# A change to a kernel

A Trainium2 kernel in raw Bass. Each change is traced through the code before it is run; then its result is given, and at the end why.

## The inputs

From the reference program:

~~~python
D_MODEL = 1024
BATCH = 1
SEQ = 512
DEPTH = 2
DEC_BATCH = 8
DEC_SEQ = 16
PAST_LEN = 256
CHUNK = 64
Q_BLOCK = 128
N_A = DEPTH // 2
N_B = DEPTH - N_A
SB_HEADS = 16
SB_HEAD_DIM = D_MODEL // SB_HEADS
SB_WIDTH = SB_HEADS * SB_HEAD_DIM
DA_HEADS = 8
DA_HEAD_DIM = D_MODEL // (2 * DA_HEADS)
DA_V_DIM = 2 * DA_HEAD_DIM
DA_WIDTH = DA_HEADS * DA_V_DIM
DA_QK_WIDTH = DA_HEADS * 2 * DA_HEAD_DIM
ROT_DIM = DA_HEAD_DIM // 4
ROPE_THETA = 500000.0
NORM_EPS = 1e-6
MASK_VALUE = -1e30
kernel_name = "yoco_stickbreak_diffattn_stream_step"
_drawn_inputs = setup_inputs
def setup_inputs(seed: int = 0) -> dict:
    key = jax.random.key(seed)
    ks = jax.random.split(key, 32)
    f32 = jnp.float32
    D = D_MODEL
    sd = D ** -0.5
    def nrm(k, shape, s=1.0):
        return jax.random.normal(k, shape, f32) * s
    def gain(k, shape):
        return 1.0 + 0.05 * jax.random.normal(k, shape, f32)
    return {
        "x_prompt": nrm(ks[0], (BATCH, SEQ, D)),
        "x_sample": nrm(ks[1], (DEC_BATCH, DEC_SEQ, D)),
        "c_prompt": nrm(ks[2], (BATCH, D)),
        "c_sample": nrm(ks[3], (DEC_BATCH, D)),
        "cache_a_k": nrm(ks[4], (N_A, DEC_BATCH, PAST_LEN, SB_HEADS, SB_HEAD_DIM)),
        "cache_a_v": nrm(ks[5], (N_A, DEC_BATCH, PAST_LEN, SB_HEADS, SB_HEAD_DIM)),
        "cache_b_k": nrm(ks[6], (DEC_BATCH, PAST_LEN, DA_HEADS, 2, DA_HEAD_DIM)),
        "cache_b_v": nrm(ks[7], (DEC_BATCH, PAST_LEN, DA_HEADS, DA_V_DIM)),
        "ln_pre_a": gain(ks[8], (N_A, D)),
        "ln_post_a": gain(ks[9], (N_A, D)),
        "mod_w_a": nrm(ks[10], (N_A, D, 3 * D), sd),
        "mod_b_a": nrm(ks[11], (N_A, 3 * D), 0.02),
        "w_in_a": nrm(ks[12], (N_A, D, 4 * SB_WIDTH), sd),
        "w_out_a": nrm(ks[13], (N_A, SB_WIDTH, D), SB_WIDTH ** -0.5),
        "ln_kv": gain(ks[14], (D,)),
        "mod_w_kv": nrm(ks[15], (D, 2 * D), sd),
        "mod_b_kv": nrm(ks[16], (2 * D,), 0.02),
        "w_kv_b": nrm(ks[17], (D, DA_QK_WIDTH + DA_WIDTH), sd),
        "ln_pre_b": gain(ks[18], (N_B, D)),
        "ln_post_b": gain(ks[19], (N_B, D)),
        "mod_w_b": nrm(ks[20], (N_B, D, 3 * D), sd),
        "mod_b_b": nrm(ks[21], (N_B, 3 * D), 0.02),
        "w_in_b": nrm(ks[22], (N_B, D, DA_QK_WIDTH + DA_WIDTH), sd),
        "w_out_b": nrm(ks[23], (N_B, DA_WIDTH, D), DA_WIDTH ** -0.5),
        "lambda_q1": nrm(ks[24], (N_B, DA_HEAD_DIM), 0.1),
        "lambda_k1": nrm(ks[25], (N_B, DA_HEAD_DIM), 0.1),
        "lambda_q2": nrm(ks[26], (N_B, DA_HEAD_DIM), 0.1),
        "lambda_k2": nrm(ks[27], (N_B, DA_HEAD_DIM), 0.1),
        "subln_b": gain(ks[28], (N_B, DA_V_DIM)),
    }
def setup_inputs(seed=0):
    import zlib
    import numpy as np
    out = dict(_drawn_inputs(seed))
    spreads = {}
    factors = {'mod_b_kv': 2.701, 'lambda_q1': 5.746, 'lambda_k1': 8.0}
    for name, (base, spread) in spreads.items():
        noise = np.random.default_rng([zlib.crc32(name.encode()), seed]).standard_normal(out[name].shape)
        drawn = base * np.exp(spread * noise) if base else spread * noise
        out[name] = __import__('jax').numpy.asarray(drawn.astype(out[name].dtype))
    for name, factor in factors.items():
        out[name] = (out[name] * factor).astype(out[name].dtype)
    return out
~~~

## The kernel

This version passes the check below. Parts that the changes do not touch are left out, as marked.

~~~python
import math
from contextlib import ExitStack
import numpy as np
import concourse.bass as bass
from concourse import mybir
from concourse.alu_op_type import AluOpType as ALU
F32 = mybir.dt.float32
BF16 = mybir.dt.bfloat16
F32R = mybir.dt.float32r
ACT = mybir.ActivationFunctionType
AX = mybir.AxisListType
P = 128
D = 1024
KT = D // P
SEQ = 512
NT = SEQ // P
NSEQ = 8
NEW = 16
TT = NT + 1
TOK = TT * P
PAST = 256
PK = PAST // P
KEYS = PAST + NEW
PAIRS = 8
HD = 64
NC = 512
ROWS = 1 + NSEQ
SCALE = HD ** -0.5
EPS = 1e-6
# ... lines 30 to 33 left out
HEAD = 8
# ... lines 35 to 65 left out
def build(nc, i, o):
    ctx = ExitStack()
    with ctx:
        def sb(name, shape, dt=F32):
            return ctx.enter_context(nc.sbuf_tensor(name, shape, dt))
        def sem(name):
            return ctx.enter_context(nc.semaphore(name))
# ... lines 73 to 78 left out
        X, RA, RB, RC, RD, KN = (region(20) for _ in range(6))
# ... lines 80 to 86 left out
        def cut(r, a, /, **dims):
            names = " ".join(dims)
            return sub(r, a, math.prod(dims.values())).rearrange(f"p ({names}) -> p {names}", **dims)
        hhl = sb("h_parts", [P, 2, KT, TOK], F32R)
        whl = sb("w_parts", [P, 2, 2, 2 * NC], F32R)
        hhi, hlo = hhl[:, 0], hhl[:, 1]
# ... lines 93 to 97 left out
        const = sb("const", [P, C_N])
        ident = const[:, C_ID:C_ID + P]
        maskf = cut(WR, 12, n=3 * P + NEW)
        maskb = sb("maskb", [P, 2 * P + NEW + P], BF16)
        mask_sb, mask_da = maskb[:, 0:P], maskb[:, P:2 * P]
        mask_new, identb = maskb[:, 2 * P:2 * P + NEW], maskb[:, 2 * P + NEW:]
        lnT = sb("lnT", [P, 3, KT])
        biasT = sb("biasT", [P, 6, KT])
        ss = sb("ss", [P, 2 * TT])
        rstd = sb("rstd", [P, 2 * TT])
        small = sb("small", [P, 64])
        ysq = sb("ysq", [P, 2, TT])
# ... lines 110 to 115 stand in the diff
        lamv = cut(RH, 1.5, a=4, d=HD)
        gvec = [[sub(X, 8 * l + 4 * b, D) for b in range(2)] for l in range(2)]
        def msum(m):
            return sub(RH, 3, NC) if m % 2 == 0 else sub(RC, 16, NC) if m < 4 else sub(X, 16, NC)
        xh, h32a = tok(KN), feat(RB)
        kT, qT, gT, v, knat, qnat = feat(RA), feat(RB), feat(RC), tok(RD), tok(KN), tok(RC)
        xh2, hkv32, hb32 = tok(RC), feat(RD), feat(RB)
        kbT, qbT, vb, kbn, qbn, obuf = feat(RA), feat(RB), tok(RD), tok(KN), tok(X), tok(X)
        ysb = tok(KN)
        junk = [sub(RH, 2 * b, NC) for b in range(2)]
        qz = cut(WR, 8, b=2, h=2, n=NC)
        AT = cut(KN, 0, h=2, j=NT, q=NC)
# ... lines 128 to 132 left out
        vnew = [sub(KN, 16, D), sub(RD, 16, D)]
        ktc = [cut(X, 8.5 * b, k=PAIRS, n=KEYS) for b in range(2)]
        qb = cut(X, 17, k=PAIRS, n=32)
        sbeta, sstay, sex = (cut(WR, 8 + 2.25 * b, g=2, n=KEYS) for b in range(3))
        sAT = cut(RH, 0, g=2, k=3, n=P)
        kcb = [cut(WR, 0, k=PK, n=D), cut(RD, 0, k=PK, n=D)]
        vcb = [kbT[:, 4 * b:4 * b + 4, 0:SEQ].rearrange("p (k c) n -> p k c n", c=2) for b in range(2)]
        vnewb = [qbT[:, 2 * b:2 * b + 2, 0:SEQ] for b in range(2)]
        ktcb = [cut(KN, 8.5 * b, k=PAIRS, n=KEYS) for b in range(2)]
        qbb = cut(KN, 17, k=PAIRS, n=32)
        WTW = P + NEW
# ... lines 144 to 150 stand in the diff
            "av": i["cache_a_v"].rearrange("a s (k p) h d -> (a s) p k (h d)", p=P),
            "bk": i["cache_b_k"].rearrange("s (k p) h c d -> s p k (h c d)", p=P),
            "bv": i["cache_b_v"].rearrange("s (k p) h d -> s p k (h d)", p=P),
        }
        out_p = {
# ... lines 156 to 175 left out
        chunks = [("ak", wa, 2), ("ak", wa, 3), ("av", wa, 4), ("av", wa, 5), ("aq", wa, 0), ("aq", wa, 1),
# ... lines 177 to 179 left out
        SL = 4
        A0, YA, B0, YB = 0, 6, 8, 14
        dst_of = {"ak": knat, "av": v, "aq": qnat, "bk": kbn, "bv": vb, "bq": qbn}
        freed, count = {}, {"act": 0, "dve": 0}
        for ci, (kind, _, _) in enumerate(chunks):
# ... lines 185 to 203 left out
        s_const, s_mask, s_x, s_c, s_vec = sem("const_in"), sem("mask_in"), sem("x_in"), sem("c_in"), sem("vectors_in")
        s_maskb, s_silu_c, s_cz, s_lam, s_lamx, s_sub = (sem(n) for n in (
            "masks_cast", "silu_c", "c_zeroed", "lambda_dots", "lambda_exp", "subln_scaled"))
        s_gb, s_first = sem("gate_vectors_in"), [sem(f"first_in{n}") for n in range(4)]
        s_w, s_mw = [sem(f"weights_in{b}") for b in range(2)], [sem(f"mod_weights_in{b}") for b in range(2)]
        s_whi, s_wlo, s_wu = sem("w_high"), sem("w_low"), sem("w_slot_used")
        s_mu, s_macc, s_msum, s_mout, s_mdone = (sem(n) for n in (
            "mod_slot_used", "mod_first_summed", "mod_partial_read", "mod_out", "mod_read"))
        s_dve = sem("dve_chain")
        s_ss, s_var, s_sqrt, s_rstd, s_xh, s_xhA = (sem(n) for n in (
            "squares_summed", "variance", "sqrt_done", "rstd_ready", "normed_dve", "normed_act"))
# ... lines 215 to 221 stand in the diff
            "y_variance", "y_sqrt", "x_updated", "x_back", "x_spilled"))
        s_gact, s_gate = sem("gate_silu"), sem("gated")
        s_zero = sem("zeroed")
        s_gw = [[sem(f"g_weights_in{l}{b}") for b in range(2)] for l in "ab"]
        s_ghi, s_glo, s_g, s_gr = ([sem(f"g_{n}_{l}") for l in "ab"] for n in ("w_high", "w_low", "projected", "read"))
        a_qz, a_vst, a_z, a_sig, a_ex, a_mul, a_t, a_at, a_av, a_or = (sem("a_" + n) for n in (
            "q_staged", "v_staged", "z_ready", "sigmoids", "scanned", "a_ready", "t_ready", "at_ready", "o_ready", "o_read"))
        c_kt, c_krA, c_krV, c_q, c_z, c_sig, c_ex, c_mul, c_t, c_at, c_av, c_or = (sem("c_" + n) for n in (
            "k_transposed", "k_read_act", "k_read_dve", "q_staged", "z_ready", "sigmoids", "scanned",
            "a_ready", "t_ready", "at_ready", "o_ready", "o_read"))
        c_k, c_v, c_vn = ([sem(f"c_{n}_in{b}") for b in range(2)] for n in ("k", "v", "vnew"))
        b_qz, b_s, b_mx, b_nb, b_p, b_rc, b_c1, b_w, b_t, b_wt, b_o, b_or = (sem("b_" + n) for n in (
            "q_staged", "s_ready", "max", "neg_max", "p_ready", "reciprocal", "coefficient", "w_ready", "t_ready",
            "wt_ready", "o_ready", "o_read"))
        (d_kt, d_krA, d_krV, d_q, d_s, d_mx, d_nb, d_p, d_rc, d_rs, d_cm, d_wt, d_wtr, d_o, d_or) = (
            sem("d_" + n) for n in ("k_transposed", "k_read_act", "k_read_dve", "q_staged", "s_ready",
                                    "max", "neg_max", "p_ready", "reciprocal", "row_scale", "combiner", "wt_ready",
                                    "wt_read", "o_ready", "o_read"))
        d_k, d_v, d_vn, d_out = ([sem(f"d_{n}{b}") for b in range(2)] for n in ("k_in", "v_in", "vnew_in", "o_out"))
        s_osq, s_oss, s_ov, s_osr, s_og, s_oin, s_out = (sem(n) for n in (
            "o_squares", "o_sums", "o_var", "o_sqrt", "o_scaled", "o_sample_in", "y_stored"))
        def wait_slot_used(eng, n):
            ci, s = divmod(n, SL)
            if s == SL - 1:
                eng.wait_ge(s_pj, TT * (ci + 1))
            else:
                eng.wait_ge(s_wu, (SL - 1) * ci + s + 1)
        def wait_read(eng, ci, t):
            for e, v_ in freed[ci, t]:
                eng.wait_ge({"act": s_pjA, "dve": s_pjV}[e], v_)
        def wait_chunk_read(eng, ci):
            for t in (TT - 2, TT - 1):
                wait_read(eng, ci, t)
        ALL = [("s", 0), ("s", 1)] + [("p", k) for k in range(KT)]
# ... lines 256 to 260 left out
        tr_of, uses = {}, []
        for st, groups, banks in STAGES:
# ... lines 263 to 271 left out
        def wait_tr_read(eng, n):
            for e in uses[n][0]:
                eng.wait_ge({"act": s_trA, "dve": s_trV}[e], tr_done(n, e))
        def wait_group_read(eng, st, grp):
            wait_tr_read(eng, next(n for n, g in tr_of[st] if g == grp))
        def wait_stage_read(eng, st):
            n = tr_of[st][-1][0]
            for e, s_ in (("act", s_trA), ("dve", s_trV)):
                if tr_done(n, e):
                    eng.wait_ge(s_, tr_done(n, e))
        def tr_dst(dst, grp):
            kind, k = grp
            return dst[:, k, 0:SEQ] if kind == "p" else dst[:, 4 * k:4 * k + 4, SEQ:TOK]
        def tr_bank(n, grp):
            b = ps[uses[n][1]]
            return b[:, :] if grp[0] == "p" else b[:, :].rearrange("p (a n) -> p a n", a=4)
        beside = {}
        for k, idx in ((0, 5), (0, 6), (1, 7), (1, 8), (2, 9)):
            beside.setdefault((A0, k), []).append(("xa", idx))
            beside.setdefault((B0, k), []).append(("xb", idx))
        for idx in range(len(ALL)):
            beside.setdefault((A0 + 2, idx + 1) if idx < 7 else (A0 + 3, idx - 6), []).append(("ka", idx))
            beside.setdefault((YB - 2, idx // 2), []).append(("kb", idx))
        for idx in range(len(HALVES[0])):
            beside.setdefault((YA - 1, idx + 1), []).append(("q1a", idx))
            beside.setdefault((YB - 1, idx + 3), []).append(("q1b", idx))
        H_BASE = {"xa": 0, "ya": KT, "kv": 2 * KT, "b": 3 * KT, "yb": 4 * KT}
        h_src = {"xa": h32a, "ya": feat(RB), "kv": hkv32, "b": hb32, "yb": gT}
        def split_ready(eng, name, k):
            if name in ("xa", "kv"):
                st = "xa" if name == "xa" else "xb"
                wait_group_read(eng, st, ("p", k))
                wait_group_read(eng, st, ("s", k // 4))
            elif name == "ya":
                eng.wait_ge(s_gate, k + 1)
            elif name == "b":
# ... lines 308 to 314 stand in the diff
        def beside_slot(n):
            return [g for k in (2 * (n % SL), 2 * (n % SL) + 1) for g in beside.get((n // SL, k), []) if g[0] in tr_out]
        block = ctx.enter_context(nc.Block())
        @block.sync
        def _(sp):
# ... lines 320 to 327 left out
            sp.dma_start(subs[:, :], i["subln_b"].rearrange("a (n b) -> (a n) b", b=1)).then_inc(s_vec, 16)
# ... lines 329 to 332 left out
            def load(n):
                ci, s = divmod(n, SL)
                if n >= 2:
                    sp.wait_ge(s_wlo, n - 1)
# ... lines 337 to 342 left out
            for l, (bias, ln) in enumerate(((i["mod_b_a"], i["ln_post_a"]), (i["mod_b_b"], i["ln_post_b"]))):
                sp.dma_start(gvec[l][0], bias[0, 2 * D:3 * D].partition_broadcast(P)).then_inc(s_gb, 16)
# ... lines 345 to 444 left out
        def _(pool):
# ... lines 446 to 478 left out
            with pool.Fori(0, PAIRS // 2) as it:
                for b in range(2):
# ... lines 481 to 483 left out
                    nc.gpsimd.tensor_copy(vst[:, b], v[:, 0:NT, bass.ts(p, P)]).then_inc(a_vst, 1)
# ... lines 485 to 499 left out
            with pool.Fori(0, PAIRS // 2) as it:
                for b in range(2):
                    stage_q(it * 2 + b, b, qbT, b_qz, b_s, NT)
            pool.wait_ge(b_or, HEAD + NT * PAIRS)
            zero(qbb)
            zero(swT[:, :, P:WTW])
            with pool.Fori(0, NSEQ // 2) as it:
                for b in range(2):
# ... lines 508 to 514 stand in the diff
            nc.scalar.activation(cT[:, :, 0:ROWS], cin, ACT.Silu).then_inc(s_silu_c, 1)
            act.wait_ge(s_lam, 1)
            nc.scalar.activation(small[:, 2:4], small[:, 0:2], ACT.Exp).then_inc(s_lamx, 1)
            def square_sums(stage, dst, ready):
                for t in range(TT):
                    ready(t)
                    nc.scalar.activation(dst[:, t, :], x[:, t, :], ACT.Square,
                                         accum_out=ss[:, TT * stage + t:TT * stage + t + 1]).then_inc(s_ss, 1)
                act.wait_ge(s_var, stage + 1)
                nc.scalar.activation(ss[:, TT * stage:TT * (stage + 1)], ss[:, TT * stage:TT * (stage + 1)],
                                     ACT.Sqrt).then_inc(s_sqrt, 1)
                act.wait_ge(s_rstd, stage + 1)
                for t in NORM_ACT:
                    nc.scalar.activation(dst[:, t, :], x[:, t, :], ACT.Copy, scale=rstd[:, TT * stage + t:TT * stage + t + 1])\
                        .then_inc(s_xhA, 1)
            def w_high(n):
                if n >= SL * len(chunks):
                    return
                act.wait_ge(s_w[n % 2], 16 * (n // 2 + 1))
                if n >= 2:
                    wait_slot_used(act, n - 2)
# ... lines 536 to 542 stand in the diff
                    for e, v_ in freed[ci, t]:
                        if e != "act":
                            continue
                        act.wait_ge(s_pj, TT * ci + t + 1)
                        if kind[0] == "y":
                            act.wait_ge(s_pjA, v_ - 1)
                            nc.scalar.activation(junk[t % 2], ps[t][:, :], ACT.Square,
                                                 accum_out=ysq[:, c, t:t + 1]).then_inc(s_pjA, 1)
                        else:
                            nc.scalar.activation(dst_of[kind][:, t, NC * (c % 2):NC * (c % 2 + 1)], ps[t][:, :],
                                                 ACT.Copy).then_inc(s_pjA, 1)
            def read_group(stage, idx, dst):
                n, grp = tr_of[stage][idx]
                if "act" in uses[n][0]:
                    act.wait_ge(s_tr, n + 1)
                    nc.scalar.activation(tr_dst(dst, grp), tr_bank(n, grp), ACT.Copy).then_inc(s_trA, 1)
            def stream(c0, c1, split=1):
                for n in range(SL * c0, SL * c1):
                    if SL * c0 + split <= n + 1 < SL * c1:
                        w_high(n + 1)
                    for stage, idx in beside_slot(n):
                        read_group(stage, idx, tr_out[stage])
                    if n % SL == SL - 1:
                        read(n // SL)
                    if n // SL == 11:
                        for k in range(2 * (n % SL), 2 * (n % SL) + 2):
                            h_high("b", k)
# ... lines 570 to 577 left out
            def modulate(stage, name, dst, vs):
                for idx, (n, (kind, k)) in enumerate(tr_of[stage]):
                    if "act" in uses[n][0]:
                        act.wait_ge(s_tr, n + 1)
# ... lines 582 to 685 left out
            def exps(p, u):
# ... lines 687 to 689 left out
                for c in range(2):
                    nc.scalar.activation(pr[:, u % 2, c, 0:w], ps[2 * (u % 2) + c][:, 0:w], ACT.Exp,
                                         bias=small[:, 16 + 4 * u + c:17 + 4 * u + c], scale=SCALE,
                                         accum_out=small[:, 32 + 4 * u + c:33 + 4 * u + c]).then_inc(b_p, 1)
            def read_wt(p, u):
# ... lines 695 to 697 left out
                nc.scalar.activation(wT[:, u % 2, 0:w], ps[4 + u % 2][:, 0:w], ACT.Copy).then_inc(b_wt, 1)
            def read_o(p, u):
                act.wait_ge(b_o, p * NT + (HEAD + u + 1))
                nc.scalar.activation(obuf[:, NT - 1 - u, bass.ts(p, P)], ps[6][:, 0:P], ACT.Copy,
                                     scale=small[:, 34 + 4 * u:35 + 4 * u]).then_inc(b_or, 1)
# ... lines 703 to 719 left out
            with act.Fori(0, PAIRS // 2 - 1) as it:
                for b in range(2):
                    pair_b(it * 2 + b, b, True)
            pair_b(PAIRS - 2, 0, True)
            pair_b(PAIRS - 1, 1, False)
            def exps_s(s):
                for g in range(2):
                    act.wait_ge(d_nb, s * 2 + (HEAD + g + 1))
# ... lines 728 to 734 stand in the diff
                act.wait_ge(d_o, s + HEAD)
                nc.scalar.activation(swT[:, 0:2, 0:P], ps[4][:, 0:2 * P].rearrange("p (k n) -> p k n", k=2), ACT.Copy)
# ... lines 737 to 742 stand in the diff
            act.wait_ge(b_or, HEAD + NT * PAIRS)
            act.wait_ge(b_w, HEAD + NT * PAIRS)
            read_k(ktcb, d_kt, d_krA, 0, 0)
# ... lines 746 to 772 stand in the diff
            chain = [0]
            def link(ins):
                chain[0] += 1
# ... lines 776 to 782 stand in the diff
                a, b = TT * stage, TT * (stage + 1)
                dve.wait_ge(s_ss, b)
                nc.vector.tensor_scalar(ss[:, a:b], ss[:, a:b], 1.0 / D, EPS, ALU.mult, ALU.add).then_inc(s_var, 1)
                dve.wait_ge(s_sqrt, stage + 1)
                nc.vector.reciprocal(rstd[:, a:b], ss[:, a:b]).then_inc(s_rstd, 1)
                dve.wait_ge(s_rstd, stage + 1)
                for t in NORM_DVE:
                    nc.vector.tensor_scalar(dst[:, t, :], x[:, t, :], rstd[:, a + t:a + t + 1], None, ALU.mult)\
# ... lines 791 to 799 left out
            def finish_task(n):
# ... lines 801 to 803 left out
                if c < 4:
# ... lines 805 to 809 left out
                    if vi % 2 == 0:
                        nc.vector.tensor_tensor(dst, src, bias, ALU.add).then_inc(s_mdone, 1)
                    else:
# ... lines 813 to 815 left out
                        nc.vector.tensor_tensor(dst, dst, ln, ALU.mult).then_inc(s_mdone, 1)
                else:
                    layer = 0 if group == "a" else 1
                    half = slice(NC * (c - 4), NC * (c - 3))
                    dve.wait_ge(s_gb, 64)
                    dst = G[layer][:, r, half]
                    link(nc.vector.tensor_tensor(dst, ps[7][:, :], gvec[layer][0][:, half], ALU.add))
                    nc.vector.tensor_tensor(dst, dst, gvec[layer][1][:, half], ALU.mult).then_inc(s_mdone, 1)
            def w_low(n):
                if n >= SL * len(chunks):
                    return
                dve.wait_ge(s_whi, n + 1)
                nc.vector.tensor_tensor(whl[:, n % 2, 1, :], wraw[n % 2], whl[:, n % 2, 0, :].bitcast(F32), ALU.subtract)\
# ... lines 829 to 835 stand in the diff
                for t in range(TT):
                    for e, v_ in freed[ci, t]:
                        if e != "dve":
                            continue
                        dve.wait_ge(s_pj, TT * ci + t + 1)
# ... lines 841 to 845 left out
                        if kind[0] == "y":
                            gate = G[int(ci >= YB)][:, int(t == NT), NC * c:NC * (c + 1)]
                            nc.vector.tensor_tensor(dst, ps[t][:, :], gate, ALU.mult).then_inc(s_pjV, 1)
                        else:
                            nc.vector.tensor_copy(dst, ps[t][:, :]).then_inc(s_pjV, 1)
            def read_group(stage, idx, dst):
                n, grp = tr_of[stage][idx]
                if "dve" in uses[n][0]:
                    dve.wait_ge(s_tr, n + 1)
                    nc.vector.tensor_copy(tr_dst(dst, grp), tr_bank(n, grp)).then_inc(s_trV, 1)
            def stream(c0, c1, split=1):
                for n in range(SL * c0, SL * c1):
                    ci, s = divmod(n, SL)
                    if SL * c0 + split <= n + 1 < SL * c1:
                        w_low(n + 1)
                    if n == SL * (YB - 1):
                        wait_chunk_read(dve, YB - 2)
                        rotate(qbn, gate0, 0, PAIRS)
                    for stage, idx in beside_slot(n):
                        read_group(stage, idx, tr_out[stage])
                    todo = tasks_of(ci - 1) if ci < YA else []
                    if s < len(todo):
                        finish_task(todo[s])
                    if s == SL - 1:
                        if ci < YA:
                            read_partial(4 + ci)
                        read(ci)
                    if ci == 11:
                        h_low("b", 2 * s)
                        h_low("b", 2 * s + 1)
                    if n == SL * 10 - 1:
                        wait_chunk_read(dve, 9)
                        rotate(kbn, gate0, 0, 2 * PAIRS)
# ... lines 879 to 1068 left out
            def combine(p, u):
                w = P * (NT - u)
                l, r, c1 = 32 + 4 * u, 34 + 4 * u, 48 + u
                dve.wait_ge(b_p, p * (2 * NT) + (HEAD + 2 * u + 2))
                dve.wait_ge(b_or, p * NT + (HEAD + u + 1 - NT))
                nc.vector.reciprocal(small[:, r:r + 2], small[:, l:l + 2]).then_inc(b_rc, 1)
                dve.wait_ge(b_rc, p * NT + (HEAD + u + 1))
                nc.vector.scalar_tensor_tensor(small[:, c1:c1 + 1], small[:, l:l + 1], small[:, r + 1:r + 2], neglam[:, :],
                                               ALU.mult, ALU.mult).then_inc(b_c1, 1)
                dve.wait_ge(b_c1, p * NT + (HEAD + u + 1))
                nc.vector.scalar_tensor_tensor(pr[:, u % 2, 0, 0:w], pr[:, u % 2, 1, 0:w], small[:, c1:c1 + 1],
                                               pr[:, u % 2, 0, 0:w], ALU.mult, ALU.add).then_inc(b_w, 1)
# ... lines 1081 to 1097 left out
            def soft_s(s):
                for g in range(2):
                    dve.wait_ge(d_s, s * 2 + (HEAD + g + 1))
                    nc.vector.tensor_reduce(small[:, 16 + g:17 + g], ps[2 + g][:, 0:KEYS], AX.X, ALU.max).then_inc(d_mx, 1)
                    dve.wait_ge(d_mx, s * 2 + (HEAD + g + 1))
                    nc.vector.tensor_scalar(small[:, 18 + g:19 + g], small[:, 16 + g:17 + g], -SCALE, None, ALU.mult)\
                        .then_inc(d_nb, 1)
                for g in range(2):
                    dve.wait_ge(d_p, s * 2 + (HEAD + g + 1))
                    nc.vector.reciprocal(small[:, 22 + g:23 + g], small[:, 20 + g:21 + g]).then_inc(d_rc, 1)
                    dve.wait_ge(d_rc, s * 2 + (HEAD + g + 1))
                    nc.vector.tensor_tensor(small[:, 24 + g:25 + g], small[:, 22 + g:23 + g], sgn[:, :], ALU.mult).then_inc(d_rs, 1)
# ... lines 1110 to 1115 stand in the diff
            with dve.Fori(0, NSEQ // 2 - 1) as it:
# ... lines 1117 to 1145 stand in the diff
            for s in (a_z, a_t, a_av, c_kt, c_z, c_t, c_av, b_s, b_t, b_o, d_kt, d_s, d_wt, d_o, *s_g):
                pe.sem_inc(s, HEAD)
            mm, tp = nc.tensor.matmul, nc.tensor.transpose
            def parts(out, a, w, start, stop):
                (ah, al), (wh, wl) = a, w
                mm(out, ah, wh, start=start, stop=False)
                mm(out, ah, wl, start=False, stop=False)
                return mm(out, al, wh, start=False, stop=stop)
            def second(n):
# ... lines 1155 to 1160 left out
                if c < 4:
                    for f in range(4):
                        last = mm(bank[:, ROWS * f:ROWS * (f + 1)], m[rows, P * f:P * (f + 1)],
                                  const[rows, C_SEL:C_SEL + ROWS], start=True, stop=True)
                else:
                    c0 = (C_EXP, C_EXS)[r]
                    last = mm(bank[:, :], const[rows, c0:c0 + P], m[rows], start=True, stop=True)
                last.then_inc(s_mout, 1)
            def first_mod(n):
# ... lines 1170 to 1172 left out
                for kk in range(2):
                    for j in range(4):
                        last = mm(ps[n % 2][32 * j:32 * j + 32, :], cT[:, 4 * kk + j, :], first[n][:, 4 * kk + j, :],
                                  start=kk == 0, stop=kk == 1)
                last.then_inc(s_macc, 1)
            def side_mods(ci, s):
# ... lines 1179 to 1181 left out
                for b in range(2):
                    pe.wait_ge(s_mw[b], 16 * (n + 1))
                    for kk in range(2):
                        j = 2 * b + kk
                        last = mm(ps[5][32 * j:32 * j + 32, :], cT[:, 2 * s + kk, :], mraw[b][:, kk, :],
                                  start=s == 0, stop=s == SL - 1, skip_group_check=True)
                last.then_inc(s_mu, 1)
            def turn(stage, idx):
                src = tr_src[stage]
                n, (kind, k) = tr_of[stage][idx]
                same = [m for m in range(n) if uses[m][1] == uses[n][1]]
                if same:
                    wait_tr_read(pe, same[-1])
                for b in range(4):
                    t, f = (b, k) if kind == "p" else (NT, 4 * k + b)
                    if stage in ("xa", "xb"):
                        ready, mine = (s_xh, NORM_DVE) if t in NORM_DVE else (s_xhA, NORM_ACT)
                        pe.wait_ge(ready, len(mine) * int(stage == "xb") + mine.index(t) + 1)
                    last = tp(ps[uses[n][1]][:, P * b:P * (b + 1)], src[:, t, P * f:P * (f + 1)], ident)
                last.then_inc(s_tr, 1)
            tr_src = {"xa": xh, "ka": knat, "q1a": qnat, "q2a": qnat, "xb": xh2, "kb": kbn, "q1b": qbn, "q2b": qbn, "og": obuf}
# ... lines 1203 to 1227 stand in the diff
                        side_mods(ci, s)
                    todo = tasks_of(ci - 1) if ci < YA else []
                    if s < len(todo):
                        if todo[s] == 4:
                            wait_stage_read(pe, "xa")
# ... lines 1233 to 1244 left out
            def gate(l, p, b, n):
                half, kq = divmod(n, 4)
                if n == 0:
                    pe.wait_ge(s_glo[l], p + (HEAD + 1))
                if kq == 0:
                    pe.wait_ge(s_gr[l], p * 2 + (HEAD + half))
                w = [whl[:, b, a, :].rearrange("p (k n) -> p k n", k=KT) for a in range(2)]
                for k in (2 * kq, 2 * kq + 1):
                    tt = slice(320 * half, 320 * (half + 1))
                    last = parts(ps[7][:, 0:320], (w[0][:, k, :], w[1][:, k, :]), (hhi[:, k, tt], hlo[:, k, tt]),
                                 k == 0, k == KT - 1)
                if kq == 3:
                    last.then_inc(s_g[l], 1)
# ... lines 1258 to 1270 left out
            def turn_a(p, u):
# ... lines 1272 to 1274 left out
                for j in range(q + 1):
                    last = tp(ps[4 + u % 2][:, P * j:P * (j + 1)], beta[:, u % 4, P * j:P * (j + 1)], ident)
                last.then_inc(a_t, 1)
            def values_a(p, b):
# ... lines 1279 to 1281 left out
                for j in range(NT):
                    for h in range(2):
                        last = mm(ps[6][HD * h:HD * (h + 1), P * j:SEQ], vst[:, b, j, HD * h:HD * (h + 1)],
# ... lines 1285 to 1307 left out
            def turn_k(kcs, k_in, ready, done, s, b):
                pe.wait_ge(k_in[b], (s - b) * 8 + 16)
                for c in range(4):
                    pe.wait_ge(done[c % 2], s * 2 + (HEAD + c // 2))
                    for a in range(2):
                        for k in range(PK):
                            last = tp(ps[c % 2][:, PAST * a + P * k:PAST * a + P * (k + 1)],
                                      kcs[b][:, k, P * (2 * c + a):P * (2 * c + a + 1)], ident)
                    last.then_inc(ready, 1)
            def scores_s(s, ktcs, b, q, k_read, staged, ready, free, add_mask):
# ... lines 1318 to 1320 left out
                for g in range(2):
                    pe.wait_ge(free, s * 2 + (HEAD + g - 1))
                    for j in range(4):
                        last = mm(ps[2 + g][32 * j:32 * j + 32, 0:KEYS], q[:, 4 * g + j, :], ktcs[b][:, 4 * g + j, :],
                                  start=True, stop=True, skip_group_check=True)
                    if add_mask:
                        last = mm(ps[2 + g][:, PAST:KEYS], identb, mask_new, start=False, stop=True, skip_group_check=True)
                    last.then_inc(ready, 1)
            def sample_a(s, b, more):
                if more:
                    turn_k(kc, c_k, c_kt, (c_krA, c_krV), s + 1, 1 - b)
                for g in range(2):
                    pe.wait_ge(c_mul, s * 2 + (HEAD + g + 1))
                    pe.wait_ge(c_at, s * 2 + (HEAD + g - 1))
                    for k in range(3):
                        w = P if k < 2 else NEW
                        last = tp(ps[4 + g][0:w, P * k:P * (k + 1)], sbeta[:, g, P * k:P * k + w], ident)
# ... lines 1338 to 1342 left out
                for g in range(2):
                    pe.wait_ge(c_at, s * 2 + (HEAD + g + 1))
                    pe.wait_ge(c_or, s * 2 + (HEAD + g - 1))
                    for a in range(4):
# ... lines 1347 to 1350 left out
                        last = mm(out, vnew[b][0:NEW, pair], sAT[0:NEW, g, 2, :], start=False, stop=True)
# ... lines 1352 to 1373 left out
            def scores_b(p, b, u):
# ... lines 1375 to 1379 left out
                for c in range(2):
                    mm(ps[2 * (u % 2) + c][:, 0:w], qz[:, b, c, P * q:P * (q + 1)], kbT[:, p, 0:w], start=True, stop=True)
                    last = mm(ps[2 * (u % 2) + c][:, P * q:w], identb, mask_da, start=False, stop=True, skip_group_check=True)
                last.then_inc(b_s, 1)
            def turn_b(p, u):
                pe.wait_ge(b_w, p * NT + (HEAD + u + 1))
                pe.wait_ge(b_wt, p * NT + (HEAD + u - 1))
                for j in range(NT - u):
                    last = tp(ps[4 + u % 2][:, P * j:P * (j + 1)], pr[:, u % 2, 0, P * j:P * (j + 1)], ident)
                last.then_inc(b_t, 1)
            def values_b(p, u):
                pe.wait_ge(b_wt, p * NT + (HEAD + u + 1))
                pe.wait_ge(b_or, p * NT + (HEAD + u))
                for j in range(NT - u):
                    last = mm(ps[6][:, 0:P], wT[:, u % 2, P * j:P * (j + 1)], vb[:, j, bass.ts(p, P)],
# ... lines 1395 to 1419 left out
            def sample_b(s, b, more):
                if more:
                    turn_k(kcb, d_k, d_kt, (d_krA, d_krV), s + 1, 1 - b)
                pe.wait_ge(d_cm, s * 2 + (HEAD + 2))
                pe.wait_ge(d_wtr, s + HEAD)
                for k in range(3):
                    w = P if k < 2 else NEW
                    for g in range(2):
                        last = mm(ps[4][0:w, P * k:P * (k + 1)], spr[:, g, P * k:P * k + w], cmat[:, g, :],
                                  start=g == 0, stop=g == 1)
                last.then_inc(d_wt, 1)
                if more:
                    scores_s(s + 1, ktcb, 1 - b, qbb, (d_krA, d_krV), d_q, d_s, d_p, False)
                pe.wait_ge(d_v[b], (s - b) * 16 + 32)
                pe.wait_ge(d_vn[b], (s - b) * 8 + 16)
                pe.wait_ge(d_wtr, s + (HEAD + 1))
                pe.wait_ge(d_or, s + HEAD)
                for g in range(2):
                    for k in range(3):
                        w = P if k < 2 else NEW
                        for j in range(4):
                            hh = 4 * g + j
                            v_ = vcb[b][:, k, g, P * j:P * (j + 1)] if k < 2 else vnewb[b][0:NEW, g, P * j:P * (j + 1)]
                            last = mm(ps[5][32 * j:32 * j + 32, P * g:P * (g + 1)], swT[0:w, k, NEW * hh:NEW * hh + 32], v_,
                                      start=k == 0, stop=k == 2, skip_group_check=True)
                last.then_inc(d_o, 1)
            pe.wait_ge(s_zero, 11)
            pe.wait_ge(b_or, HEAD + NT * PAIRS)
            turn_k(kcb, d_k, d_kt, (d_krA, d_krV), 0, 0)
            scores_s(0, ktcb, 0, qbb, (d_krA, d_krV), d_q, d_s, d_p, False)
            with pe.Fori(0, NSEQ // 2 - 1) as it:
                for b in range(2):
                    sample_b(it * 2 + b, b, True)
            sample_b(NSEQ - 2, 0, True)
# ... lines 1454 to 1461 stand in the diff
_OUTS = [("y_p", (1, SEQ, D)), ("y_s", (NSEQ, NEW, D)), ("ak_p", (1, 1, SEQ, 16, HD)), ("av_p", (1, 1, SEQ, 16, HD)),
         ("bk_p", (1, SEQ, 8, 2, HD)), ("bv_p", (1, SEQ, 8, P)), ("ak_s", (1, NSEQ, NEW, 16, HD)),
         ("av_s", (1, NSEQ, NEW, 16, HD)), ("bk_s", (NSEQ, NEW, 8, 2, HD)), ("bv_s", (NSEQ, NEW, 8, P))]
def kernel(**inputs):
    import concourse.bacc as _bacc
    from concourse.bass_utils import run_bass_kernel_spmd as _run
    a = {k: np.ascontiguousarray(x) for k, x in inputs.items()}
    def columns(rows):
        return np.ascontiguousarray(rows.reshape(-1, KT, P).transpose(2, 0, 1))
# ... lines 1471 to 1481 left out
    ins = {n: nc.dram_tensor(f"in_{n}", x.shape, F32, kind="ExternalInput").ap() for n, x in arrays.items()}
    outs = {n: nc.dram_tensor(f"out_{n}", shape, F32, kind="ExternalOutput").ap() for n, shape in _OUTS}
    ins["x_scratch"] = nc.dram_tensor("x_scratch", (P, TT, D), F32, kind="Internal").ap()
    ins["o_scratch"] = nc.dram_tensor("o_scratch", (NSEQ, NEW, 2, 4, P), F32, kind="Internal").ap()
# ... lines 1486 to 1488 left out
~~~

## The check

Each version is built for the chip and then run in the instruction-level simulator with its race detector on. The run must end, and the outputs must be finite and agree with the reference within bounds. A version can fail by a data race, a semaphore race, a deadlock, NaN or inf, wrong values, a read of memory that it has not written, or a refusal by the build. The simulator fills memory that was never written with NaN and refuses most reads of bytes that still belong to an earlier tile. The race detector takes semaphore waits and drains, with what follows from them, as order. Queue order serves between TensorE's matmuls and transposes, except in the row-tile case below; on another engine it does not order a compute instruction's write after an earlier compute instruction's read, whatever the distance. It also counts as data races, when nothing orders them, two engines on one PSUM bank and 32-partition quadrant, reads included; two matmuls from different row tiles of one tiling mode into one bank and quadrant; and two Pool instructions in which different Q7 cores both read or both write the same 16 partitions, the cores being counted from each operand's start partition. A wait on an engine's compute instruction covers its earlier compute instructions. Most reads of SBUF or PSUM bytes last written under another tensor's name are refused, padding included.

## Change 1, to the kernel above

~~~diff
--- before.py
+++ after.py
@@ -110,6 +110,7 @@
         yvar = sb("yvar", [P, 3, TT])
         neglam = sb("neglam", [P, 1])
         sgn = sb("sgn", [P, 1])
+        osum = sb("osum", [P, TT * PAIRS])
         subs = sb("subs", [P, 1])
         first = [cut(r, 0, k=KT, n=NC) for r in (RA, RB, RC, RD)]
         cT, cin = cut(RH, 0, k=KT, r=32), cut(RH, 1, k=KT, r=ROWS)
@@ -144,7 +145,7 @@
         swT = cut(KN, 18, k=3, n=WTW)
         gate0 = G[0][:, :, :].rearrange("p a n -> p (a n)")
         spr, cmat, osb = cut(gate0, 0, g=2, n=KEYS), cut(gate0, 3, g=2, n=P), cut(gate0, 4, b=2, n=2 * P)
-        sq = cut(gate0, 0, b=2, n=D)
+        osq = qbT[:, 4:6, 0:SEQ]
         ps = [ctx.enter_context(nc.psum_tensor(f"bank{b}", [P, NC], F32)) for b in range(8)]
         caches = {
             "ak": i["cache_a_k"].rearrange("a s (k p) h d -> (a s) p k (h d)", p=P),
@@ -215,7 +216,7 @@
         NORM_DVE, NORM_ACT = (4, 0, 2), (1, 3)
         s_tr, s_trA, s_trV = sem("transposed"), sem("transposed_read_act"), sem("transposed_read_dve")
         s_pj, s_pjA, s_pjV = sem("projected"), sem("projected_read_act"), sem("projected_read_dve")
-        s_hhi, s_hlo = sem("h_high"), sem("h_low")
+        s_hhi, s_hlo, s_hhs, s_hls = sem("h_high"), sem("h_low"), sem("h_high_samples"), sem("h_low_samples")
         s_stored = {n: sem("stored_" + n) for n in ("ak", "av", "bk", "bv")}
         s_rot = sem("rotated")
         s_yv, s_ysr, s_x2, s_xr, s_xs = (sem(n) for n in (
@@ -308,7 +309,8 @@
                 wait_slot_used(eng, SL * 11 + k // 2)
             else:
                 wait_group_read(eng, "og", ("p", k))
-                wait_group_read(eng, "og", ("s", k // 4))
+        def h_columns(name):
+            return slice(0, SEQ if name == "yb" else TOK)
         def split_behind(idx):
             return {2: 0, 3: 1, 4: 2, 5: 3, 7: 4, 8: 5, 9: 6}.get(idx)
         tr_out = {"ka": kT, "q1a": qT, "kb": kbT, "q1b": qbT}
@@ -508,7 +510,7 @@
                     stage_new(it * 2 + b, b, kbT, qbT, ktcb, qbb, d_q, d_s)
         @block.scalar
         def _(act):
-            for s in (a_sig, a_at, c_sig, c_krA, c_at, b_p, b_wt, b_or, d_p, d_krA, d_wtr, d_or, *d_out, *s_ghi, *s_gr):
+            for s in (a_sig, a_at, c_sig, c_krA, c_at, b_p, b_wt, b_or, d_p, d_krA, d_wtr, d_or, s_osq, *d_out, *s_ghi, *s_gr):
                 act.sem_inc(s, HEAD)
             act.wait_ge(s_c, 16)
             act.wait_ge(s_cz, 1)
@@ -536,7 +538,8 @@
                 nc.scalar.activation(whl[:, n % 2, 0, :], wraw[n % 2], ACT.Copy).then_inc(s_whi, 1)
             def h_high(name, k):
                 split_ready(act, name, k)
-                nc.scalar.activation(hhi[:, k, :], h_src[name][:, k, :], ACT.Copy).then_inc(s_hhi, 1)
+                n = h_columns(name)
+                nc.scalar.activation(hhi[:, k, n], h_src[name][:, k, n], ACT.Copy).then_inc(s_hhi, 1)
             def read(ci):
                 kind, c = chunks[ci][0], chunks[ci][2]
                 for t in range(TT):
@@ -728,7 +731,10 @@
                     act.wait_ge(d_wt, s + HEAD)
                     nc.scalar.activation(spr[:, g, :], ps[2 + g][:, 0:KEYS], ACT.Exp, bias=small[:, 18 + g:19 + g],
                                          scale=SCALE, accum_out=small[:, 20 + g:21 + g]).then_inc(d_p, 1)
-            def sample_b(s, b, more):
+            def squares(t):
+                act.wait_ge(s_oss, t + HEAD)
+                nc.scalar.activation(osq, obuf[:, t, :].rearrange("p (c n) -> p c n", c=2), ACT.Square).then_inc(s_osq, 1)
+            def sample_b(s, b, more, tile=None):
                 if more:
                     read_k(ktcb, d_kt, d_krA, s + 1, 1 - b)
                 act.wait_ge(d_wt, s + (HEAD + 1))
@@ -737,6 +743,8 @@
                 nc.scalar.activation(swT[0:NEW, 2, 0:P], ps[4][0:NEW, 2 * P:3 * P], ACT.Copy).then_inc(d_wtr, 1)
                 if more:
                     exps_s(s + 1)
+                if tile is not None:
+                    squares(tile)
                 act.wait_ge(d_o, s + (HEAD + 1))
                 act.wait_ge(d_out[b], (s - b) * 32 + HEAD)
                 nc.scalar.activation(osb[:, b], ps[5][:, 0:2 * P], ACT.Copy).then_inc(d_or, 1)
@@ -746,27 +754,30 @@
             exps_s(0)
             with act.Fori(0, NSEQ // 2 - 1) as it:
                 for b in range(2):
-                    sample_b(it * 2 + b, b, True)
-            sample_b(NSEQ - 2, 0, True)
+                    sample_b(it * 2 + b, b, True, (it * 1, None)[b])
+            sample_b(NSEQ - 2, 0, True, NT - 1)
+            def head_root(columns, n):
+                act.wait_ge(s_ov, n)
+                nc.scalar.activation(osum[:, columns], osum[:, columns], ACT.Sqrt).then_inc(s_osr, 1)
+            head_root(slice(0, NT * PAIRS), 1)
             sample_b(NSEQ - 1, 1, False)
             act.wait_ge(s_gr[1], HEAD + 2 * PAIRS)
             w_high(SL * YB)
-            for b in range(2):
-                act.wait_ge(d_out[b], HEAD + 16 * 4 * NSEQ // 2)
-            act.wait_ge(d_wt, HEAD + NSEQ)
-            for t in range(TT):
-                if t == NT:
-                    act.wait_ge(s_oin, 16)
-                if t >= 2:
-                    act.wait_ge(s_oss, t - 1)
-                nc.scalar.activation(sq[:, t % 2, :], obuf[:, t, :], ACT.Square).then_inc(s_osq, 1)
-            act.wait_ge(s_ov, 1)
-            nc.scalar.activation(small[:, 0:40], small[:, 0:40], ACT.Sqrt).then_inc(s_osr, 1)
+            w_high(SL * YB + 1)
             for k in range(KT):
                 nc.scalar.activation(gT[:, k, :], gT[:, k, :], ACT.Silu).then_inc(s_gact, 1)
-            for k in range(KT):
+            act.wait_ge(s_oin, 16)
+            squares(NT)
+            for k in range(KT // 2):
                 h_high("yb", k)
-            stream(YB, len(chunks))
+            head_root(slice(NT * PAIRS, TT * PAIRS), 2)
+            for k in range(KT // 2, KT):
+                h_high("yb", k)
+            for j in range(2):
+                wait_group_read(act, "og", ("s", j))
+                part = (slice(None), slice(4 * j, 4 * j + 4), slice(SEQ, TOK))
+                nc.scalar.activation(hhi[part], gT[part], ACT.Copy).then_inc(s_hhs, 1)
+            stream(YB, len(chunks), 2)
             y_root(1)
         @block.vector
         def _(dve):
@@ -776,7 +787,7 @@
                 ins.then_inc(s_dve, 1)
                 dve.wait_ge(s_dve, chain[0])
             for s in (a_ex, a_mul, a_or, c_ex, c_mul, c_or, c_krV, b_mx, b_nb, b_rc, b_c1, b_w, d_mx, d_nb, d_rc, d_rs,
-                      d_cm, d_krV, *s_glo):
+                      d_cm, d_krV, s_oss, *s_glo):
                 dve.sem_inc(s, HEAD)
             nc.vector.memset(cT[:, :, ROWS:32], 0.0).then_inc(s_cz, 1)
             def norm(stage, dst):
@@ -829,7 +840,8 @@
                     .then_inc(s_wlo, 1)
             def h_low(name, k):
                 dve.wait_ge(s_hhi, H_BASE[name] + k + 1)
-                nc.vector.tensor_tensor(hlo[:, k, :], h_src[name][:, k, :], hhi[:, k, :].bitcast(F32), ALU.subtract)\
+                n = h_columns(name)
+                nc.vector.tensor_tensor(hlo[:, k, n], h_src[name][:, k, n], hhi[:, k, n].bitcast(F32), ALU.subtract)\
                     .then_inc(s_hlo, 1)
             def read(ci):
                 kind, c = chunks[ci][0], chunks[ci][2]
@@ -1110,6 +1122,10 @@
                     dve.wait_ge(d_rs, s * 2 + (HEAD + g + 1))
                     nc.vector.tensor_scalar(cmat[:, g, :], const[:, C_PAIR + P * g:C_PAIR + P * (g + 1)],
                                             small[:, 24 + g:25 + g], None, ALU.mult).then_inc(d_cm, 1)
+            def head_sums(t):
+                dve.wait_ge(s_osq, t + (HEAD + 1))
+                out = osum[:, bass.ts(t, PAIRS)]
+                nc.vector.tensor_reduce(out, osq.rearrange("p c (h e) -> p c h e", e=P), AX.X, ALU.add).then_inc(s_oss, 1)
             dve.wait_ge(b_or, HEAD + NT * PAIRS)
             read_k(ktcb, d_kt, d_krV, 0, 0)
             soft_s(0)
@@ -1117,29 +1133,46 @@
                 for b in range(2):
                     read_k(ktcb, d_kt, d_krV, it * 2 + (b + 1), 1 - b)
                     soft_s(it * 2 + (b + 1))
+                    if b == 0:
+                        head_sums(it)
             read_k(ktcb, d_kt, d_krV, NSEQ - 1, 1)
             soft_s(NSEQ - 1)
+            head_sums(NT - 1)
+            def head_variance(c0, c1):
+                dve.wait_ge(s_oss, HEAD + c1)
+                c = slice(PAIRS * c0, PAIRS * c1)
+                nc.vector.tensor_scalar(osum[:, c], osum[:, c], 1.0 / P, EPS, ALU.mult, ALU.add).then_inc(s_ov, 1)
+            def head_norm(n, c0, c1):
+                c = slice(PAIRS * c0, PAIRS * c1)
+                dve.wait_ge(s_osr, n)
+                link(nc.vector.reciprocal(osum[:, c], osum[:, c]))
+                for t in range(c0, c1):
+                    o3 = obuf[:, t, :].rearrange("p (h e) -> p h e", h=PAIRS)
+                    rms = osum[:, PAIRS * t:PAIRS * (t + 1)].unsqueeze(2).to_broadcast([P, PAIRS, P])
+                    nc.vector.tensor_tensor(o3, o3, rms, ALU.mult).then_inc(s_og, 1)
+            def gate_groups(groups):
+                for n, grp in groups:
+                    dve.wait_ge(s_tr, n + 1)
+                    dve.wait_ge(s_gact, KT + (KT if grp[0] == "s" else grp[1] + 1))
+                    nc.vector.scalar_tensor_tensor(tr_dst(gT, grp), tr_bank(n, grp), subs[:, 0:1], tr_dst(gT, grp),
+                                                   ALU.mult, ALU.mult).then_inc(s_trV, 1)
+            head_variance(0, NT)
+            head_norm(1, 0, NT)
             w_low(SL * YB)
-            for t in range(TT):
-                dve.wait_ge(s_osq, t + 1)
-                nc.vector.tensor_reduce(small[:, 8 * t:8 * t + 8], sq[:, t % 2, :].rearrange("p (h e) -> p h e", h=PAIRS),
-                                        AX.X, ALU.add).then_inc(s_oss, 1)
-            dve.wait_ge(s_oss, TT)
-            nc.vector.tensor_scalar(small[:, 0:40], small[:, 0:40], 1.0 / P, EPS, ALU.mult, ALU.add).then_inc(s_ov, 1)
-            dve.wait_ge(s_osr, 1)
-            link(nc.vector.reciprocal(small[:, 0:40], small[:, 0:40]))
-            for t in range(TT):
-                o3 = obuf[:, t, :].rearrange("p (h e) -> p h e", h=PAIRS)
-                nc.vector.tensor_tensor(o3, o3, small[:, 8 * t:8 * t + 8].unsqueeze(2).to_broadcast([P, PAIRS, P]), ALU.mult)\
-                    .then_inc(s_og, 1)
-            for n, grp in tr_of["og"]:
-                dve.wait_ge(s_tr, n + 1)
-                dve.wait_ge(s_gact, KT + (KT if grp[0] == "s" else grp[1] + 1))
-                nc.vector.scalar_tensor_tensor(tr_dst(gT, grp), tr_bank(n, grp), subs[:, 0:1], tr_dst(gT, grp), ALU.mult, ALU.mult)\
-                    .then_inc(s_trV, 1)
-            for k in range(KT):
+            gate_groups(tr_of["og"][:KT])
+            head_variance(NT, TT)
+            for k in range(KT // 2):
                 h_low("yb", k)
-            stream(YB, len(chunks))
+            w_low(SL * YB + 1)
+            head_norm(2, NT, TT)
+            gate_groups(tr_of["og"][KT:])
+            for j in range(2):
+                dve.wait_ge(s_hhs, j + 1)
+                part = (slice(None), slice(4 * j, 4 * j + 4), slice(SEQ, TOK))
+                nc.vector.tensor_tensor(hlo[part], gT[part], hhi[part].bitcast(F32), ALU.subtract).then_inc(s_hls, 1)
+            for k in range(KT // 2, KT):
+                h_low("yb", k)
+            stream(YB, len(chunks), 2)
             residual(1)
         @block.tensor
         def _(pe):
@@ -1203,25 +1236,37 @@
             natural_ready = {"ka": lambda: wait_chunk_read(pe, A0 + 1), "q1a": lambda: wait_chunk_read(pe, YA - 2),
                              "kb": lambda: pe.wait_ge(s_rot, 1), "q1b": lambda: pe.wait_ge(s_rot, 2)}
             def project(ci, name):
-                for s in range(SL):
+                steps = [(k, t) for k in range(KT) for t in range(TT)]
+                if ci == YB:
+                    late = [(k, NT) for k in range(KT // 2)]
+                    early = [(k, t) for k in range(KT // 2) for t in range(NT)]
+                    steps = early + late + steps[TT * KT // 2:]
+                for k, t in steps:
+                    s, kk = divmod(k, 2)
                     n = SL * ci + s
-                    pe.wait_ge(s_wlo, n + 1)
-                    w = [whl[:, n % 2, a, :].rearrange("p (k n) -> p k n", k=2) for a in range(2)]
-                    for kk in range(2):
-                        k = 2 * s + kk
+                    if ci == YB and (k, t) == late[0]:
+                        for idx in range(KT, len(ALL)):
+                            pe.wait_ge(s_og, TT)
+                            turn("og", idx)
+                    if t == 0:
+                        if kk == 0:
+                            pe.wait_ge(s_wlo, n + 1)
                         for stage, idx in beside.get((ci, k), []):
                             if idx == 0:
                                 natural_ready[stage]()
                             turn(stage, idx)
                         pe.wait_ge(s_hlo, H_BASE[name] + k + 1)
-                        for t in range(TT):
-                            if k == 0 and ci:
-                                wait_read(pe, ci - 1, t)
-                            tt = slice(P * t, P * (t + 1))
-                            last = parts(ps[t][:, :], (hhi[:, k, tt], hlo[:, k, tt]), (w[0][:, kk, :], w[1][:, kk, :]),
-                                         k == 0, k == KT - 1)
-                            if k == KT - 1:
-                                last.then_inc(s_pj, 1)
+                    if t == NT and name == "yb":
+                        pe.wait_ge(s_hls, k // 4 + 1)
+                    if k == 0 and ci:
+                        wait_read(pe, ci - 1, t)
+                    w = [whl[:, n % 2, a, :].rearrange("p (k n) -> p k n", k=2)[:, kk, :] for a in range(2)]
+                    tt = slice(P * t, P * (t + 1))
+                    last = parts(ps[t][:, :], (hhi[:, k, tt], hlo[:, k, tt]), w, k == 0, k == KT - 1)
+                    if k == KT - 1:
+                        last.then_inc(s_pj, 1)
+                    if kk == 0 or t < NT:
+                        continue
                     if s < SL - 1:
                         last.then_inc(s_wu, 1)
                     if ci < YA:
@@ -1454,8 +1499,8 @@
             sample_b(NSEQ - 1, 1, False)
             pe.wait_ge(d_or, HEAD + NSEQ)
             pe.wait_ge(s_gr[1], HEAD + 2 * PAIRS)
-            for idx in range(len(ALL)):
-                pe.wait_ge(s_og, NT if idx < KT else TT)
+            pe.wait_ge(s_og, NT)
+            for idx in range(KT):
                 turn("og", idx)
             for ci in range(YB, len(chunks)):
                 project(ci, "yb")
~~~

### Trace

1. The hunks in order.
- `osum`: new SBUF tensor [128, 40] fp32, 160 bytes per partition.
- `sq` in `gate0` gives way to `osq = qbT[:, 4:6, 0:SEQ]`, which lies in region RB.
- New semaphores `s_hhs`, `s_hls`.
- `split_ready` for "yb" loses its sample-group wait; new `h_columns`.
- ACT adds `HEAD` to `s_osq`; `h_high` takes a column slice.
- ACT gets `squares(t)`, called from `sample_b` with a tile.
- ACT tail: `head_root`, two `w_high` calls, Silu, `squares(NT)`, split `h_high`, sample parts, `stream(..., 2)`.
- DVE adds `HEAD` to `s_oss`; `h_low` takes a column slice.
- DVE gets `head_sums(t)`, called in the sample loop; its tail has `head_variance`, `head_norm`, `gate_groups`, split `h_low`.
- PE: `project` is a flat step list with a special order for `ci == YB`; only the prompt "og" groups are turned before it.

2. `osq` placement. `qbT` is `feat(RB)`, [128, 8, 640] fp32. Slices 4 and 5, columns 0 to 511, are taken. `vnewb` takes slices 0 to 3, and `vcb` lies in `kbT`, which is RA. `stage_new` receives `qbT`, but its body is left out. Pool's earlier `stage_q` reads of `qbT` precede `b_qz`, then PE scores, then `b_or`; ACT has `act.wait_ge(b_or, HEAD + NT * PAIRS)` before the sample loop. The first write to `osq` is ACT's own `squares`, and the first read is `head_sums` after `s_osq`. No conflict appears in the printed lines.

3. Handshake in the loop. Is the pair `s_osq`/`s_oss` balanced for the prompt tiles? Both start at 8.
- Trip it=0: ACT waits `s_oss` >= 0+8, writes `osq`, and `s_osq` becomes 9. DVE waits `s_osq` >= 9, reduces to `osum[:, 0:8]`, and `s_oss` becomes 9.
- Trip it=1: ACT waits 9, DVE waits 10, and `s_oss` becomes 10.
- Trip it=2, the last of `NSEQ // 2 - 1` = 3: `s_oss` becomes 11.
- After the loop, ACT `sample_b(NSEQ - 2, 0, True, NT - 1)` runs tile 3 with a wait of 11, and DVE `head_sums(NT - 1)` waits 12. Both semaphores end at 12.

Overwriting `osq` always follows DVE's completed read, so this part is ordered.

4. Could the loop placement deadlock? ACT at sample s runs `exps_s(s + 1)` and then `squares`. DVE runs `soft_s(s + 1)` and then `head_sums`. `soft_s` needs `d_p` from `exps_s`, which ACT issues earlier. ACT's following `d_o` wait depends on PE and no later DVE work. The order is consistent.

5. Operand of the reduction. The input is `osq.rearrange("p c (h e) -> p c h e", e=P)`, [128, 2, 4, 128], reduced over the last dim; the output is [128, 8]. Each has eight results per partition, and c*4+h matches the head order of `obuf[:, t, :]`. Whether the builder insists on equal output dims is not shown; the Trainium skill does not say. An operand has a 4-D layout, so the input is expressible on the chip.

6. Prompt statistics. DVE `head_variance(0, NT)` waits `s_oss` >= 8+4 = 12, which is met, and raises `s_ov` to 1. ACT `head_root(slice(0, 32), 1)` stands after `sample_b(6)` and raises `s_osr` to 1. DVE `head_norm(1, 0, NT)` waits it, takes the reciprocal behind `link`, and scales four tiles, so `s_og` = 4. ACT's reads of these `obuf` tiles ended at `s_osq` 12, which DVE has waited on. Nothing is unordered.

7. Weight slots. `w_high(57)` waits `wait_slot_used(act, 55)`: divmod(55, 4) = (13, 3), so `s_pj` >= 70, long met. The gate use of `whl` ended by `act.wait_ge(s_gr[1], HEAD + 2 * PAIRS)`. With split 2, `stream` begins at slot 58, so 57 is not repeated. The SP loads behind it are partly left out.

8. Sample tile, ACT side. After Silu, ACT waits `s_oin` and calls `squares(NT)`: `act.wait_ge(s_oss, 4 + 8)` is met at 12. It writes `osq`, and `s_osq` becomes 13. ACT then runs `h_high("yb", 0..3)`, each waiting for a prompt "og" group that DVE reads.

9. Sample tile, DVE side. Who reduces those squares? After `w_low(SL * YB)` the lines are `gate_groups(tr_of["og"][:KT])`, then `head_variance(NT, TT)`. The latter begins `dve.wait_ge(s_oss, HEAD + c1)` with c1 = TT = 5, that is, 13.

The increments of `s_oss` are the initial 8 and one per `head_sums`. `head_sums` is defined by this change, so any caller would be a `+` line. The callers are `head_sums(it)`, three trips, and `head_sums(NT - 1)`. No `head_sums(NT)` exists. Could a line be hidden? The hunk header claims 46 new lines, and counting from `for b in range(2)` to `def _(pe)` gives 46. Every removed `s_oss` increment was in the deleted `for t in range(TT)` loop. `s_oss` therefore stops at 12.

10. Consequence, followed through. DVE stops at `s_oss` >= 13, in front of `h_low("yb", 0)`. ACT finishes four `h_high` calls and stops in `head_root(..., 2)` at `s_ov` >= 2, which only `head_variance(NT, TT)` would raise. PE enters `project(YB, "yb")`, passes `s_wlo` for slot 56, and stops at `s_hlo` >= 33. Nobody else increments `s_oss`. All three wait for ever.

11. Does the run reach that point? PE turns "og" groups 0 to 7 after `s_og` >= 4; DVE reads each after `s_tr` and `s_gact`; ACT's Silu precedes `squares(NT)`, so the groups finish and DVE arrives at the wait.

12. The remaining `project` rewrite. For other chunks the steps keep the old k, t order; `side_mods` and `s_wu` still follow kk == 1, t == 4. For YB the early steps need only slots 56 and 57, and their `s_wu` increments come in the late steps, before slot 58 is needed. The late turns wait `s_og` >= 5. This order would hold if DVE ever got there.

13. Sample parts of `hhi`/`hlo`: `s_hhs` and `s_hls` each count to 2, and PE waits `k // 4 + 1`. Balanced, but never reached.

14. Ranking. The missing fifth reduction is certain on every schedule: `s_oss` ends at 12 while DVE waits for 13. The only earlier doubt is the builder's view of the reduction's output shape, which no printed line supports as a refusal. No race was found ahead of the stall. The forecast is a hang.

Verdict before the run: it deadlocks (chance of passing: 2 in 100).

### Result

The version deadlocked.

~~~text
DeadlockException: Deadlock detected!
simulate(): machine quiescent with 20 timeline(s) still parked — deadlock:
  core 0 I-2429: parked on SemWait { wait: SyncWait { sync_type: semaphore, id: 235, ant_name: Some("o_var"), wait_mode: sem_ge_imm, wait_value: Some(2), wait_reg: None }, receive_overhead_ns: 8 }
  core 0 I-3999: parked on SemWait { wait: SyncWait { sync_type: semaphore, id: 234, ant_name: Some("o_sums"), wait_mode: sem_ge_imm, wait_value: Some(13), wait_reg: None }, receive_overhead_ns: 7 }
[cut]
~~~

## Trying a fix

Step 9 found this fault: `o_sums` parked at 13 is `head_variance(NT, TT)`, and `o_var` parked at 2 is `head_root` behind it. The rest of the message is cut. The repair supplies `head_sums(NT)` directly before that variance, after the prompt gates.

~~~diff
--- before.py
+++ after.py
@@ -1161,4 +1161,5 @@
             w_low(SL * YB)
             gate_groups(tr_of["og"][:KT])
+            head_sums(NT)
             head_variance(NT, TT)
             for k in range(KT // 2):
~~~

`squares(NT)` raises `s_osq` to 13, the exact count that `head_sums(NT)` waits for, and the reduction fills `osum[:, 32:40]` and raises `s_oss` to 13. The variance, root and norm of the sample tile can then follow. The risk lies in what the stall hid: the late "og" turns run with banks 0 to 3 mid-accumulation, and their banks, like any transfer into RB, are left out. A pass is likely. Chance of passing: 80 in 100.

The patched version passed the check.

The run confirms that the missing reduction was the fault and that this place for it serves. It shows no fault from the late "og" turns or from transfers into RB, both of which the forecast raised on left-out lines; the patched version was not run on a chip. The patch cures the fault and gives up no part of the change. By the printed waits, the call could also stand before `gate_groups(tr_of["og"][:KT])`, but the gates would then wait for the sample tile's squares.

## Why change 1 failed

A wait for at least a count is met only if the code holds enough increments. The rule comes from the code. Before the change, one DVE loop over all `TT` tiles held each wait on the squares together with its reduction, so no tile could be left out. The missing call took the sums away, not only the count. A chip would hang too: the Trainium skill's page on debugging hangs names unsatisfiable semaphore waits as a cause.

The trace in hindsight. The forecast was right, and by the real cause. Step 9 decided it by listing the callers of `head_sums`, and step 10 predicted both parked waits that the message prints. The result settles step 5's doubt: the build accepted the reduction of [128, 2, 4, 128] into eight columns, since the run reached the later wait. The patched version, which keeps the `project` order and the sample parts, bears out steps 12 and 13 in the simulator. Steps 2 and 7 rested partly on left-out lines, `stage_new` and the SP loads; the check of the patched version raised no objection there.

To carry over. When a change splits one loop over tiles into separate producer and consumer calls, count the calls on both engines up to the last tile, and compare the semaphore's final value with each wait on it.
